# A change to a kernel

A Trainium2 kernel in raw Bass. Each change is traced through the code before it is run; then its result is given, and at the end why.

## The inputs

From the reference program:

~~~python
D_MODEL = 1024
BATCH = 1
SEQ = 1024
DEPTH = 1
GRID_W = 64
CTX_LEN = 256
HY_WIDTH = D_MODEL // 4
NA_HEAD_DIM = 64
NA_WIDTH = D_MODEL // 2
NA_HEADS = NA_WIDTH // NA_HEAD_DIM
LRU_WIDTH = D_MODEL // 4
LRU_BLOCKS = 4
MIX_WIDTH = HY_WIDTH + NA_WIDTH + LRU_WIDTH
IN_WIDTH = 3 * HY_WIDTH + 3 * NA_WIDTH + 2 * LRU_WIDTH
HY_ORDER = 2
HY_SHORT_CONV = 3
HY_BANDS = 16
HY_EMB = 2 * HY_BANDS + 1
HY_FILTER_HIDDEN = 64
HY_FAST_DECAY = 0.3
HY_SLOW_DECAY = 1.5
HY_DECAY_TARGET = 1e-2
NA_WIN_ROWS = 8
NA_WIN_COLS = 16
NA_COL_BLOCK = 16
NA_KEY_COLS = 32
LRU_CONV = 4
LRU_C = 8.0
D_FF = -(-8 * D_MODEL // (3 * 256)) * 256
RMS_EPS = 1e-6
NEG_INF = -1e30
kernel_name = 'hybrid_hyena_natten_rglru_diffusion_block'
~~~

The reference program's inputs, by name, type and shape:

~~~text
x: float32 [1, 1024, 1024]
c: float32 [1, 1024]
ctx: float32 [1, 256, 1024]
c_ctx: float32 [1024]
ada_w: float32 [1, 1024, 6144]
ada_b: float32 [1, 6144]
g_mix_pre: float32 [1, 1024]
g_mix_post: float32 [1, 1024]
g_ffn_pre: float32 [1, 1024]
g_ffn_post: float32 [1, 1024]
w_in: float32 [1, 1024, 2816]
w_out: float32 [1, 1024, 1024]
hy_conv_w: float32 [1, 3, 768]
hy_conv_b: float32 [1, 768]
hy_f_w1: float32 [1, 33, 64]
hy_f_b1: float32 [1, 64]
hy_f_w2: float32 [1, 64, 64]
hy_f_b2: float32 [1, 64]
hy_f_w3: float32 [1, 64, 1024]
hy_f_freq: float32 [1, 2, 64]
hy_bias: float32 [1, 2, 256]
na_rpb: float32 [1, 8, 15, 31]
lru_conv_w: float32 [1, 4, 256]
lru_conv_b: float32 [1, 256]
lru_wa: float32 [1, 2, 4, 64, 64]
lru_ba: float32 [1, 2, 256]
lru_wi: float32 [1, 2, 4, 64, 64]
lru_bi: float32 [1, 2, 256]
lru_lam: float32 [1, 2, 256]
ffn_w_gu: float32 [1, 1024, 5632]
ffn_w_down: float32 [1, 2816, 1024]
~~~

## The kernel

This version passes the check below. Parts that the changes do not touch are left out, as marked.

~~~python
import math
from contextlib import ExitStack
import numpy as np
import concourse.bass as bass
from concourse import mybir
F32 = mybir.dt.float32
F32R = mybir.dt.float32r
ALU = mybir.AluOpType
ACT = mybir.ActivationFunctionType
AX = mybir.AxisListType.X
ds = bass.ds
P = 128
D = 1024
SEQ = 1024
CTX = 256
KT = D // P
HALF = 512
GRID_W = 64
ROWS = SEQ // GRID_W
HY = D // 4
# ... lines 21 to 33 left out
RAD = 8
GRP = P // RAD
NG = P // GRP
# ... lines 37 to 42 left out
    for fi in range(2, len(FEATS)):
        out += [(fi, a, z) for a, z in (THIRDS if 10 <= fi < 18 else HALVES)]
    return out
JOBS = lat_jobs()
# ... lines 47 to 58 stand in the diff
    ang = np.pi * ((i[:, None] * (2 * i[None, :] + 1)) % 512) / 256
    c1 = np.stack([np.cos(ang), -np.sin(ang)], 1)
    mf = np.zeros((GRP, P, P))
# ... lines 62 to 73 stand in the diff
        q, G = g // GRP, g % GRP
        for b in range(RAD):
            for part in range(2):
                row, src = 32 * (b % 4) + part * GRP + gi, q * 16 + part * 8 + b
                for ri in range(2):
                    m2[row, grp, b // 4, ri, gi * RAD:(gi + 1) * RAD] = mf[G, src, ri * 64 + q * RAD:ri * 64 + (q + 1) * RAD]
    c1g = c1.reshape(P, 2, NG, GRP).transpose(0, 2, 1, 3)
# ... lines 81 to 88 stand in the diff
    z = np.concatenate([tt[:, None], np.cos(ang), np.sin(ang)], 1).astype(np.float32).T
    deltas = np.abs(np.linspace(math.log(1e-2) / 0.3, math.log(1e-2) / 1.5, HY, dtype=np.float32))
    decay = np.exp(-tt[:, None] * deltas[None, :]).astype(np.float32)
    mask = []
    for rb, kind, _ in TABLES:
# ... lines 94 to 101 left out
        ok = (ok_r[:, :, None] & ok_c[:, None, :]).reshape(P, 3, 4, w).transpose(0, 1, 3, 2)
        mask.append(np.where(ok, 0.0, NEG).reshape(P, KROWS * w))
    mask = np.concatenate(mask, 1)
    return {
# ... lines 106 to 113 stand in the diff
    }
KROWS = 12
KIND_COLS = ((0, 24), (8, 32), (40, 24))
BLOCK_COLS = (0, 8, 24, 40)
TABLES = ((0, 1, False), (0, 0, True), (0, 2, True), (1, 0, False), (1, 2, False), (1, 1, True))
# ... lines 119 to 130 left out
def program(nc, A, out):
    ctx = ExitStack()
    with ctx:
        base = 16512
        def at(name, off, shape, dt=F32):
            return nc.alloc_sbuf_tensor_at(name, [P] + list(shape), dt, offset=base + off)
        def sem(name):
            return ctx.enter_context(nc.semaphore(name))
        P_HY, P_Q, P_KV, P_XG, H_, S_, SM = 24576, 49152, 65536, 116736, 124928, 157696, 206848
# ... lines 140 to 143 left out
        p_hy = at("p_hy", P_HY, [6, SEQ])
# ... lines 145 to 156 left out
        c1g = at("c1g", 114688, [NG, 2 * GRP])
# ... lines 158 to 176 left out
        m2 = at("m2", 98304, [NG, 2, 2, P])
# ... lines 178 to 182 left out
        V_ = P_KV + 20480
        l_u = [at("l_u0", V_, [ALL]), at("l_u1", V_ + 5120, [ALL])]
        l_r = [at("l_r0", P_KV, [ALL]), at("l_r1", V_ + 10240, [ALL])]
        l_i = [at("l_i0", P_KV + 5120, [ALL]), at("l_i1", V_ + 15360, [ALL])]
        l_a = [at("l_a0", P_KV + 10240, [ALL]), at("l_a1", P_Q, [ALL])]
        l_h = at("l_h", P_Q + 5120, [ALL])
# ... lines 189 to 204 stand in the diff
        qh = [at("qh0", H_ + 18432, [8, P], F32R), at("qh1", H_ + 10240, [8, P], F32R)]
        ql = [at("ql0", H_ + 22528, [8, P], F32R), at("ql1", H_ + 14336, [8, P], F32R)]
# ... lines 207 to 209 left out
        tb = [at("tb0", S_ + 36864, [T_COLS]), at("tb1", V_, [T_COLS])]
# ... lines 211 to 241 left out
        ident = small("ident", [P])
# ... lines 243 to 262 left out
        ps = ctx.enter_context(nc.psum_tensor("ps", [P, 8, 512], F32))
        raw_ld = [sem("raw_ld0"), sem("raw_ld1")]
        hi_done, lo_done, job_done, acc_free = sem("hi_done"), sem("lo_done"), sem("job_done"), sem("acc_free")
        ada_ld = [sem("ada_ld0"), sem("ada_ld1")]
        mix_ld = [sem(f"mix_ld{q}") for q in range(4)]
        id_ld, colc_ps, ada_mm, arow_ok, k_e, k_inv, k_max = [sem(n) for n in ("id_ld", "colc_ps", "ada_mm", "arow_ok", "k_e", "k_inv", "k_max")]
        mod_done, mod_rd = sem("mod_done"), sem("mod_rd")
        nrm_ok, kh_ok = [sem(n) for n in ("nrm_ok", "kh_ok")]
        ks_out = [sem(f"ks_out{r}") for r in range(4)]
        spec = nc.dram_tensor("spec", (2, NG, P, 2, HY), F32, kind="Internal").ap()
        lraw_ld = [sem("lraw_ld0"), sem("lraw_ld1")]
# ... lines 274 to 282 stand in the diff
        dchain = sem("dchain")
        achain = sem("achain")
        cols_ps, cols_ok = sem("cols_ps"), sem("cols_ok")
        silt_ok, sil_ok, silp_ok = sem("silt_ok"), sem("sil_ok"), sem("silp_ok")
        f_ps, f_arg, f_sin = sem("f_ps"), sem("f_arg"), sem("f_sin")
        k_ps, k_abs, k_eo, k_sum = [sem("k_" + n) for n in ("ps", "abs", "eo", "sum")]
        amix_ok = sem("amix_ok")
        x_sq, x_rs, x_sqrt, x_n, x_tp, x_mod, x_hi, x_lo = [sem("x_" + n) for n in ("sq", "rs", "sqrt", "n", "tp", "mod", "hi", "lo")]
        lw_ld, l_conv, l_gp, l_gate, l_dve, l_act, l_done, lam_a, lam_d = [
            sem(n) for n in ("lw_ld", "l_conv", "l_gp", "l_gate", "l_dve", "l_act", "l_done", "lam_a", "lam_d")]
        c_ok, c_tp, c_ev, z_ok, z_tp, z_ev = [sem(n) for n in ("c_ok", "c_tp", "c_ev", "z_ok", "z_tp", "z_ev")]
        mask_ld, rz_ok, rz_ld, rp_ld, rs_ld, v_tp, v_ev, kl_ok, t_ok, qk_done, mx_ok, exp_ok, t_done, pt_a, pv_done, ot_free, modp, tz_ok = [
            sem(n) for n in ("mask_ld", "rz_ok", "rz_ld", "rp_ld", "rs_ld", "v_tp", "v_ev", "kl_ok", "t_ok", "qk_done",
                             "mx_ok", "exp_ok", "t_done", "pt_a", "pv_done", "ot_free", "modp", "tz_ok")]
        g_ld = [sem("g_ld0"), sem("g_ld1")]
        rpad = nc.dram_tensor("rpad", (HEADS, BIAS_R, BIAS_C), F32, kind="Internal").ap()
        rskew = nc.dram_tensor("rskew", (HEADS, 16, BIAS_R, 32), F32, kind="Internal").ap()
        m_ld, n_sum, o_ea = sem("m_ld"), sem("n_sum"), sem("o_ea")
        m_hi, m_lo, xr_ld, gates_ok, n_sq, n_ps, n_var, n_sqrt, n_fin, n_tp, n_x1, n_h, n_hh, n_hl, bst_ok, f_mm = [
            sem(n) for n in ("m_hi", "m_lo", "xr_ld", "gates_ok", "n_sq", "n_ps", "n_var", "n_sqrt", "n_fin",
                             "n_tp", "n_x1", "n_h", "n_hh", "n_hl", "bst_ok", "f_mm")]
        g_tanh, g_a, g_ah, g_al, dn_done, dn_free, y_ok = [
            sem(n) for n in ("g_tanh", "g_a", "g_ah", "g_al", "dn_done", "dn_free", "y_ok")]
        o_tp, o_ev, st_out = sem("o_tp"), sem("o_ev"), [sem("st_out0"), sem("st_out1")]
        block = ctx.enter_context(nc.Block())
        w_in = A["w_in"][0].rearrange("(k p) n -> p k n", p=P)
        w_out = A["w_out"][0].rearrange("(k p) n -> p k n", p=P)
        w_gu = A["ffn_w_gu"][0].rearrange("(k p) n -> p k n", p=P)
        w_dn = A["ffn_w_down"][0].rearrange("(k p) n -> p k n", p=P)
# ... lines 312 to 317 stand in the diff
            src = (mix_hy[:, k] if k < 2 else p_q[:, k - 2] if k < 6 else p_xg[:, k - 6])
            return src[:, HS[h]]
        def lat_pieces(j):
            fi, a, z = JOBS[j]
# ... lines 322 to 334 left out
            row, end = max(a - CTX, 0) // GRID_W, (z - CTX) // GRID_W
# ... lines 336 to 347 left out
        def z_view(ap, q):
            return ap.rearrange("p c (h q n) -> p h q c n", h=2, q=4)[:, :, q]
# ... lines 350 to 358 left out
        def _(sp):
# ... lines 360 to 387 left out
            def ada_dma(dst, q, n, src, landed):
                if n is not None:
                    sp.wait_ge(mod_rd, n)
                sp.dma_start(dst[:, q, :].rearrange("p (k n) -> p k n", n=P), src).then_inc(landed[q], 16)
# ... lines 392 to 396 left out
            for q in range(4):
# ... lines 398 to 400 left out
                if q == 1:
                    sp.dma_start(c1g[:].rearrange("p a n -> p (a n)"), A["c1g"]).then_inc(k_tab, 16)
                    sp.dma_start(m2[:].rearrange("p a b c n -> p (a b c n)"), A["m2"]).then_inc(k_tab, 16)
            sp.dma_start(hrow[0:1, :], A["hy_bias"].rearrange("a o c -> a (o c)")).then_inc(hrow_ld, 16)
# ... lines 405 to 409 left out
            sp.dma_start(rpad[:, 4:19, 8:39], A["na_rpb"][0]).then_inc(rp_ld, 16)
# ... lines 411 to 413 left out
            for n in range(2 * NG):
                g, ri = n // 2, n % 2
                sp.wait_ge(kv_ok, n + 1)
                for o in range(2):
                    sp.dma_start(spec[o, g, :, ri, :], kev[:, n % 4, o * HY:(o + 1) * HY]).then_inc(ks_out[n % 4], 16)
            for r in range(4):
                sp.wait_ge(ks_out[r], 128)
            for g, name in enumerate(("lru_wa", "lru_wi")):
                for d in range(2):
                    for c in range(2):
                        for e in range(2):
                            sp.dma_start(l_w[64 * e:64 * e + 64, g * 4 + d * 2 + c, :], A[name][0, d, 2 * c + e]).then_inc(lw_ld, 16)
# ... lines 426 to 456 stand in the diff
                        sp.dma_start(gt[hp % 2][16 * r:16 * r + 16, e].rearrange("p m k -> p (m k)"),
                                     rskew[2 * hp + e, :, 7 - r:23 - r, :].rearrange("c m k -> c (m k)")).then_inc(g_ld[hp % 2], 16)
# ... lines 459 to 461 left out
            sp.wait_ge(ljob, len(JOBS))
            sp.dma_start(mask[:], A["mask"]).then_inc(mask_ld, 16)
# ... lines 464 to 515 left out
        def _(act):
# ... lines 517 to 618 left out
            def lat_split(fi):
# ... lines 620 to 623 left out
                act.activation(w_hi[:, b, :], raw[:, b, :], ACT.Copy).then_inc(lhi, 1)
            def lat_out(j):
                act.wait_ge(ljob, j + 1)
# ... lines 627 to 633 stand in the diff
                if q == 0:
                    act.wait_ge(lam_d, 2)
                if q >= 2:
                    act.wait_ge(l_done, q - 1)
                for g, dst in ((0, l_r[b]), (1, l_i[b])):
                    for part, (o0, w) in enumerate(PARTS):
                        act.wait_ge(l_gp, (q * 2 + g) * 3 + part + 1)
                        act.activation(dst[:, o0:o0 + w], ps[:, 2 + g * 3 + part, 0:w], ACT.Tanh, scale=0.5,
                                       bias=hbias[:, g * 4 + d * 2 + c:g * 4 + d * 2 + c + 1]).then_inc(l_gate, 1)
            def lru_decay(q, acts):
                c, d, b = q // 2, q % 2, q % 2
                act.wait_ge(l_gate, q * 6 + 6)
# ... lines 646 to 653 left out
                act.activation(l_q[:], l_q[:], ACT.Tanh, scale=0.7978845608028654).then_inc(l_act, 1)
            def channels_in(c):
# ... lines 656 to 671 stand in the diff
            lat_split(1)
# ... lines 673 to 681 stand in the diff
                    lat_split(fi + 1)
                if j == 7:
# ... lines 684 to 693 stand in the diff
                    lru_decay(1, 2)
                if j == 10:
# ... lines 696 to 700 left out
                    lru_gates(3)
                if j == 14:
# ... lines 703 to 714 stand in the diff
                b = hp % 2
                if hp >= 2:
                    act.wait_ge(qk_done, 8 * (hp - 1))
                act.activation(kh[b][:], p_kv[:, hp, :], ACT.Copy)
                for rb in range(2):
                    ins = act.activation(qh[b][:, 4 * rb:4 * rb + 4].rearrange("p b (r c) -> p b r c", c=16), by_block(p_q[:, hp, :], rb), ACT.Copy)
                ins.then_inc(kh_ok, 1)
            for r in range(2):
                act.wait_ge(lfree[r], 27)
            key_heads(0)
            for g in range(0, 18, 2):
                act.wait_ge(v_tp, g + 1)
                dst, src = value_tiles(g)
                act.activation(dst, src, ACT.Copy).then_inc(v_ev, 1)
            for n in range(33):
                if n < 32:
                    kind = BLOCKS_Q[n % 8][2]
                    L = BLOCKS_Q[n % 8][3] + CTX
# ... lines 733 to 736 left out
                if n >= 1:
# ... lines 738 to 744 left out
                    act.activation(pT[:, u % 2, :, 4, :], ps[:, 6, 0:256].rearrange("p (a b) -> p a b", b=P), ACT.Copy).then_inc(pt_a, 1)
# ... lines 746 to 748 left out
            def mix_heads(h, hi):
                for k in range(KT):
                    act.activation(hi[:, k, :], mix_src(k, h), ACT.Copy).then_inc(m_hi, 1)
# ... lines 752 to 819 left out
        def _(pool):
# ... lines 821 to 858 left out
            def bias_table(hp, kind):
                rb, cols, _ = TABLES[kind]
# ... lines 861 to 885 left out
            def mix_rests(h, ks, hi, lo):
                for k in ks:
                    pool.wait_ge(m_hi, KT * h + k + 1)
                    pool.tensor_tensor(lo[:, k, :], mix_src(k, h), hi[:, k, :].bitcast(F32), ALU.subtract).then_inc(m_lo, 1)
            def h2_rests(h, ks):
                for k in ks:
                    pool.wait_ge(n_hh, KT * h + k + 1)
                    pool.tensor_tensor(hb_lo[:, k, :], sq[:, k % 2, :], hb_hi[:, k, :].bitcast(F32), ALU.subtract).then_inc(n_hl, 1)
# ... lines 894 to 920 left out
        def _(dve):
            class Chain:
                def __init__(self):
                    self.n, self.i, self.per = 0, None, 0
                def __call__(self, ins):
# ... lines 926 to 931 stand in the diff
                    assert self.n - self.start == self.per, (self.n - self.start, self.per)
                    self.n, self.i = self.start + self.per * times, None
            link = Chain()
            def evac(i, J, dst, scale=1.0):
                dve.wait_ge(job_done, J + 1)
                dve.tensor_scalar(dst, i, scale, None, ALU.mult).then_inc(acc_free, 1)
            for _ in range(2):
                dve.nop().then_inc(acc_free, 1)
                dve.nop().then_inc(dn_free, 1)
                dve.nop().then_inc(mod_done, 1)
# ... lines 942 to 957 left out
            dve.nop().then_inc(k_e, 1)
# ... lines 959 to 1063 left out
            def lru_conv(c):
# ... lines 1065 to 1072 left out
                for k, sh in ((0, -2), (1, -1), (3, 1)):
                    for a, z in ((0, CTX), (CTX, ALL)):
                        lo, hi = (a - sh, z) if sh < 0 else (a, z - sh)
# ... lines 1076 to 1078 left out
            def lru_inner(c):
                dve.wait_ge(lfree[0], 4 + c)
                dve.wait_ge(lfree[1], 4 + c)
# ... lines 1082 to 1085 left out
                dve.nop().then_inc(l_dve, 1)
# ... lines 1087 to 1092 left out
            def lru_forward(q):
                link(dve.tensor_tensor_scan(l_h[:], l_a[0][:], l_i[0][:], 0.0, ALU.mult, ALU.add))
                dve.nop().then_inc(l_done, 1)
# ... lines 1096 to 1100 left out
            def lru_join(q, acts):
# ... lines 1102 to 1106 left out
                dve.nop().then_inc(l_done, 1)
            def short_conv(c):
                dve.wait_ge(lfree[1], 6 + c)
                x, y = p_hy[:, c, :], conv[:, c % 2, :]
                w = lambda k: colB[:, 6 * k + c:6 * k + c + 1]
                if c >= 2:
                    dve.wait_ge(c_tp, c - 1)
                link(dve.tensor_scalar(y, x, w(1), colB[:, 18 + c:19 + c], ALU.mult, ALU.add))
# ... lines 1115 to 1170 stand in the diff
                    hp, (rb, cb, kind, L, _) = n // 8, BLOCKS_Q[n % 8]
                    at0 = T_AT[kind] if TABLES[kind][2] else T_AT[kind] - CTX
# ... lines 1173 to 1191 left out
            dve.nop().then_inc(modp, 1)
# ... lines 1193 to 1195 left out
            for k in range(5):
                dve.wait_ge(m_hi, k + 1)
                dve.tensor_tensor(hb_lo[:, k, :], mix_src(k, 0), hb_hi[:, k, :].bitcast(F32), ALU.subtract).then_inc(m_ld, 1)
# ... lines 1199 to 1310 left out
        def _(pe):
# ... lines 1312 to 1420 left out
            def lat_job(j):
                fi, a, z = JOBS[j]
                b = fi % 2
                dst = ps[:, j % 2, 0:z - a]
                if j >= 2:
                    pe.wait_ge(lfree[j % 2], j // 2)
# ... lines 1427 to 1436 left out
            def lru_gates(q):
                c, d = q // 2, q % 2
                pe.wait_ge(l_conv, c + 1)
                for g in range(2):
                    for part, (o0, w_) in enumerate(((0, 256), (256, 512), (768, 512))):
                        if q:
                            pe.wait_ge(l_gate, (q - 1) * 6 + g * 3 + part + 1)
                        for e in range(2):
                            ee = slice(64 * e, 64 * e + 64)
                            ins = pe.matmul(ps[ee, 2 + g * 3 + part, 0:w_], l_w[ee, g * 4 + d * 2 + c, :], l_u[c][ee, o0:o0 + w_],
                                            start=True, stop=True)
# ... lines 1448 to 1542 stand in the diff
                if g >= 4:
                    pe.wait_ge(v_ed if g % 2 else v_ev, g // 2 - 1)
                for j in range(4):
# ... lines 1546 to 1549 left out
                        n = 4 * w
                    else:
# ... lines 1552 to 1557 stand in the diff
            def scores(n):
                hp, (rb, cb, kind, L, local_first) = n // 8, BLOCKS_Q[n % 8]
# ... lines 1560 to 1565 left out
                for i, (q_, k_) in enumerate(((qh[b], kh[b]), (qh[b], kl[b]), (ql[b], kh[b]))):
                    for part in range(2):
                        for e in range(2):
                            hh = slice(64 * e, 64 * e + 64)
                            if part == 0:
                                rhs = k_[hh, CTX + 256 * rb:CTX + 256 * rb + KROWS * GRID_W].rearrange("p (g k) -> p g k", g=3)[:, :, 4 * BLOCK_COLS[cb]:4 * (BLOCK_COLS[cb] + w)]
                                dst = ps[:, 2 * e, 512 - L:512] if local_first else ps[:, 2 * e + 1, 0:L]
                            else:
                                rhs = k_[hh, 0:CTX]
                                dst = ps[:, 2 * e + 1, 0:CTX] if local_first else ps[:, 2 * e, 512 - CTX:512]
# ... lines 1576 to 1719 left out
~~~

## The check

Each version is built for the chip and then run in the instruction-level simulator with its race detector on. The run must end, and the outputs must be finite and agree with the reference within bounds. A version can fail by a data race, a semaphore race, a deadlock, NaN or inf, wrong values, a read of memory that it has not written, or a refusal by the build. The simulator fills memory that was never written with NaN and refuses most reads of bytes that still belong to an earlier tile.

## Change 1, to the kernel above

~~~diff
--- before.py
+++ after.py
@@ -47,12 +47,12 @@
 FIRST = [min(j for j, job in enumerate(JOBS) if job[0] == fi) for fi in range(len(FEATS))]
 LAST = [max(j for j, job in enumerate(JOBS) if job[0] == fi) for fi in range(len(FEATS))]
 GATES_AFTER = {6: 0, 7: 1, 11: 2, 13: 3}
-FFT_AT = (23, 34)
-def fft_step(j):
-    for o in range(2):
-        if FFT_AT[o] <= j < FFT_AT[o] + 10:
-            return o, j - FFT_AT[o]
-    return None
+PAIRS = ((0, 4), (2, 6), (1, 5), (3, 7))
+FORWARD_AT = {23: (0, 0), 24: (0, 1), 38: (1, 0), 39: (1, 1)}
+INVERSE_AT = {35: (0, 0), 36: (0, 1), 50: (1, 0), 51: (1, 1)}
+TURN_AT = {22: (0, 1), 25: (2, 3), 41: (4, 5)}
+ACT_ONLY = 20
+RSQ2 = math.sqrt(0.5)
 def host_tables():
     t = np.arange(SEQ)
     i = np.arange(P)
@@ -62,12 +62,12 @@
     for g in range(P):
         q, G = g // GRP, g % GRP
         for j in range(RAD):
-            f, sign = (g + 256 * j, 1.0) if j < 4 else (255 - g + 256 * (j - 4), -1.0)
+            f, sign = (g + 256 * j, 1.0) if j < 4 else (255 - g + 256 * (7 - j), -1.0)
             for b in range(RAD):
                 psi = np.pi * ((b * (2 * f + 1)) % 4096) / 2048
                 zre, zim, row = q * 16 + b, q * 16 + 8 + b, q * RAD + j
                 mf[G, zre, row], mf[G, zim, row] = np.cos(psi), sign * np.sin(psi)
-                mf[G, zre, 64 + row], mf[G, zim, 64 + row] = -np.sin(psi), sign * np.cos(psi)
+                mf[G, zre, 64 + row], mf[G, zim, 64 + row] = -sign * np.sin(psi), np.cos(psi)
     m2 = np.zeros((P, NG, 2, 2, P))
     for g in range(P):
         grp, gi = g // GRP, g % GRP
@@ -81,8 +81,12 @@
     selc = np.zeros((P, 2))
     for r in range(4):
         selc[32 * r, 0], selc[32 * r + 1, 1] = 1.0, 1.0
-    mi2 = m2.transpose(4, 1, 3, 2, 0)
-    c1ig = np.tile(c1.reshape(P, 2, NG, GRP).transpose(1, 3, 2, 0).reshape(2 * GRP, NG, P), (4, 1, 1))
+    a = np.arange(P)
+    th = np.stack([np.pi * (((8 * a[:, None] + b) * (2 * a[None, :] + 1)) % 4096) / 2048 for b in range(RAD)])
+    ftab = np.stack([np.cos(th), -np.sin(th)], 2)
+    order = [b for pair in PAIRS for b in pair]
+    itab = ftab.transpose(3, 0, 2, 1)[:, order]
+    ftab = ftab.transpose(1, 0, 2, 3)[:, order]
     tt = t.astype(np.float32) / np.float32(SEQ)
     bands = np.arange(1, 17, dtype=np.float32)
     ang = np.float32(2 * math.pi) * tt[:, None] * bands[None, :]
@@ -106,8 +110,8 @@
         "m2": np.ascontiguousarray(m2.reshape(P, NG * 4 * P).astype(np.float32)),
         "c1g": np.ascontiguousarray(c1g.reshape(P, NG * 2 * GRP).astype(np.float32)),
         "selc": np.ascontiguousarray(selc.astype(np.float32)),
-        "mi2": np.ascontiguousarray(mi2.reshape(P, NG * 4 * P).astype(np.float32)),
-        "c1ig": np.ascontiguousarray(c1ig.reshape(P, NG * P).astype(np.float32)), "zfeat": np.ascontiguousarray(z),
+        "ftab": np.ascontiguousarray(ftab.reshape(P, RAD * 2 * P).astype(np.float32)),
+        "itab": np.ascontiguousarray(itab.reshape(P, RAD * 2 * P).astype(np.float32)), "zfeat": np.ascontiguousarray(z),
         "decay": np.ascontiguousarray(decay.reshape(P, KT, HY)),
         "mask": np.ascontiguousarray(mask.astype(np.float32)), "ident": np.eye(P, dtype=np.float32),
         "ones": np.ones((P, P), np.float32),
@@ -189,16 +193,11 @@
         l_q = at("l_q", P_Q + 10240, [SEQ])
         l_w = at("l_w", P_Q + 14336, [8, 64])
         conv = at("conv", 98304, [2, SEQ])
-        kspec = at("kspec", P_Q, [2, 2, HY])
-        m2s = at("m2s", P_Q + 4096, [2, 2, 2, P])
-        mis = at("mis", P_Q + 8192, [2, 2, 2, P])
-        zs = at("zs", P_Q + 12288, [2, HY])
-        yf = at("yf", P_Q + 14336, [2, HY])
         XR_ = P_KV + 40960
-        prod = at("prod", XR_, [2, HY])
-        wf = at("wf", XR_ + 2048, [2 * HY])
-        c1f = at("c1f", XR_ + 4096, [NG, 2 * GRP])
-        c1ig = at("c1ig", XR_ + 5120, [NG, P])
+        fx = at("fx", P_HY, [90, HY])
+        tabs = at("tabs", XR_ + 2048, [4, 2, P])
+        kf0 = [at("kf0", V_, [6, 2, HY]), at("kf0b", XR_ + 6144, [2, 2, HY])]
+        kf1 = at("kf1", P_Q, [RAD, 2, HY])
         mix_hy = at("mix_hy", P_HY, [2, SEQ])
         kh = [at("kh0", 0, [ALL], F32R), at("kh1", H_, [ALL], F32R)]
         kl = [at("kl0", 5120, [ALL], F32R), at("kl1", H_ + 5120, [ALL], F32R)]
@@ -274,9 +273,8 @@
         lfree = [sem("lfree0"), sem("lfree1")]
         lhi, llo, ljob, x_r, k_bias, hrow_ld, v_ed = [sem(n) for n in ("lhi", "llo", "ljob", "x_r", "k_bias", "hrow_ld", "v_ed")]
         k_tab, k_s1, k_zs, kv_ps, kv_ok, k_acc = [sem(n) for n in ("k_tab", "k_s1", "k_zs", "kv_ps", "kv_ok", "k_acc")]
-        h_tab, f1_ps, f1_ev, f2_ps, p_ok, i1_ps, i1_ev, i2_ps = [
-            sem(n) for n in ("h_tab", "f1_ps", "f1_ev", "f2_ps", "p_ok", "i1_ps", "i1_ev", "i2_ps")]
-        kspec_ld, m2_ld, mi_ld = [[sem(f"{n}{r}") for r in range(2)] for n in ("kspec_ld", "m2_ld", "mi_ld")]
+        f1_ps, f1_cp, f1_ev, p_ok, v_ok, i2_ps, tab_ld = [sem(n) for n in ("f1_ps", "f1_cp", "f1_ev", "p_ok", "v_ok", "i2_ps", "tab_ld")]
+        kspec_ld = [sem("kspec_ld0"), sem("kspec_ld1")]
         par_ld, flt_ld, dec_ld = sem("par_ld"), sem("flt_ld"), sem("dec_ld")
         x_ld = [sem(f"x_ld{r}") for r in range(4)]
         xs_ld = [sem("xs_ld0"), sem("xs_ld1")]
@@ -312,6 +310,18 @@
         ada = A["ada_w"][0].rearrange("(k p) n -> p k n", p=P)
         x_tok = A["x"][0]
         c_tok = A["ctx"][0]
+        V_ROWS = {}
+        def rows(r):
+            lo, hi = min(r), max(r)
+            ap = fx[:, lo:hi + 1:hi - lo, :]
+            return ap if r[0] == lo else ap[:, ::-1, :]
+        def first_rows(o):
+            first, second = (0, 8) if o else (24, 32)
+            lists = {}
+            for i, (x, y) in enumerate(PAIRS):
+                r = (first if i < 2 else second) + 4 * (i % 2)
+                lists[x], lists[y] = (r, r + 1), (r + 2, r + 3)
+            return lists
         TILES = [(c_tok, t) for t in range(2)] + [(x_tok, t) for t in range(KT)]
         HS = [slice(0, HALF), slice(HALF, SEQ)]
         def mix_src(k, h):
@@ -426,31 +436,34 @@
             for fi in range(2, 10):
                 lat_raw(fi)
             sp.wait_ge(l_conv, 2)
-            sp.dma_start(c1f[:].rearrange("p a n -> p (a n)"), A["c1g"]).then_inc(h_tab, 16)
-            sp.dma_start(c1ig[:].rearrange("p a n -> p (a n)"), A["c1ig"]).then_inc(h_tab, 16)
             def fft_tables(n):
-                o, g = n // NG, n % NG
-                if n >= 2:
-                    sp.wait_ge(f2_ps, n - 1)
-                sp.dma_start(m2s[:, n % 2].rearrange("p a b c -> p (a b c)"), A["m2"][:, g * 4 * P:(g + 1) * 4 * P]).then_inc(m2_ld[n % 2], 16)
-                if n >= 2:
-                    sp.wait_ge(p_ok, n - 1)
-                sp.dma_start(kspec[:, n % 2], spec[o, g]).then_inc(kspec_ld[n % 2], 16)
-                if n >= 2:
-                    sp.wait_ge(i1_ps, n - 1)
-                sp.dma_start(mis[:, n % 2].rearrange("p a b c -> p (a b c)"), A["mi2"][:, g * 4 * P:(g + 1) * 4 * P]).then_inc(mi_ld[n % 2], 16)
+                o, part = n // 4, n % 4
+                src = A["ftab" if part < 2 else "itab"]
+                sp.dma_start(tabs[:].rearrange("p b r n -> p (b r n)"), src[:, (part % 2) * 8 * P:(part % 2 + 1) * 8 * P]).then_inc(tab_ld, 16)
+            def fft_filter(o):
+                by_turn = spec[o].rearrange("n (g j) r c -> j (n g) r c", j=RAD)
+                for j in range(RAD):
+                    dst = kf1[:, j] if o else kf0[0][:, j] if j < 6 else kf0[1][:, j - 6]
+                    sp.dma_start(dst, by_turn[j]).then_inc(kspec_ld[o], 16)
             sp.wait_ge(l_done, 4)
             fft_tables(0)
-            fft_tables(1)
             lat_raw(10)
             lat_raw(11)
+            fft_filter(0)
             for j in range(FIRST[10], len(JOBS)):
                 fi = JOBS[j][0]
                 if j == FIRST[fi] and fi + 2 < len(FEATS):
                     lat_raw(fi + 2)
-                at = fft_step(j)
-                if at and 1 <= at[1] <= 8 and at[0] * NG + at[1] + 1 < 2 * NG:
-                    fft_tables(at[0] * NG + at[1] + 1)
+                if j in FORWARD_AT:
+                    o, part = FORWARD_AT[j]
+                    sp.wait_ge(f1_ps, 4 * o + 2 * part + 2)
+                    fft_tables(4 * o + part + 1)
+                if j in INVERSE_AT and j != max(INVERSE_AT):
+                    o, part = INVERSE_AT[j]
+                    sp.wait_ge(i2_ps, 4 * o + 2 * part + 2)
+                    fft_tables(4 * o + part + 3)
+                    if part:
+                        fft_filter(1)
             def bias_dma(hp):
                 for e in range(2):
                     for r in range(8):
@@ -627,7 +640,7 @@
                 pieces = lat_pieces(j)
                 for i, (dst, src, scale) in enumerate(pieces):
                     ins = act.activation(dst, src, ACT.Copy, scale=scale)
-                ins.then_inc(lfree[1], 1)
+                ins.then_inc(lfree[j % 2], 1)
             PARTS = ((0, 256), (256, 512), (768, 512))
             def lru_gates(q):
                 c, d, b = q // 2, q % 2, q % 2
@@ -656,16 +669,10 @@
                 act.wait_ge(c_tp, c + 1)
                 act.activation(p_hy[:, c, :], ps[:, 4 + 2 * (c % 2):6 + 2 * (c % 2), :].rearrange("p a n -> p (a n)"),
                                ACT.Copy).then_inc(c_ev, 1)
-            def rows_in(n):
-                act.wait_ge(f1_ps, n + 1)
-                if n:
-                    act.wait_ge(f2_ps, n)
-                act.activation(zs[:].rearrange("p h c -> p (h c)"), ps[:, 2, :], ACT.Copy).then_inc(f1_ev, 1)
-            def rows_back(n):
-                act.wait_ge(i1_ps, n + 1)
-                if n:
-                    act.wait_ge(i2_ps, n)
-                act.activation(wf[:], ps[:, 2, :], ACT.Copy).then_inc(i1_ev, 1)
+            def second_in(o, i):
+                act.wait_ge(f1_ps, 4 * o + (4 if o and i == 2 else i + 1))
+                act.activation(rows(first_rows(o)[PAIRS[i][1]]), ps[:, 3 + (2 * i) % 6, :].rearrange("p (r c) -> p r c", r=2),
+                               ACT.Copy).then_inc(f1_cp, 1)
             act.wait_ge(mod_done, 18)
             act.wait_ge(x_sq, 10)
             lat_split(0)
@@ -673,9 +680,13 @@
             tile_head(8)
             tile_head(9)
             for j in range(len(JOBS)):
-                fi, at = JOBS[j][0], fft_step(j)
-                if at and at[1] < NG:
-                    rows_in(at[0] * NG + at[1])
+                fi = JOBS[j][0]
+                for c in TURN_AT.get(j, ()):
+                    channels_in(c)
+                if j in FORWARD_AT:
+                    o, part = FORWARD_AT[j]
+                    second_in(o, 2 * part)
+                    second_in(o, 2 * part + 1)
                 if j == 5:
                     lat_split(2)
                 elif j >= 6 and j == FIRST[fi] and fi + 1 < len(FEATS):
@@ -684,10 +695,14 @@
                     lru_gates(0)
                 if j == 9:
                     lru_gates(1)
-                if j % 2:
+                if j % 2 or j >= ACT_ONLY:
+                    if j == FIRST[14]:
+                        act.wait_ge(p_ok, 1)
+                    if j == FIRST[16]:
+                        act.wait_ge(c_tp, 6)
+                    if j == FIRST[18]:
+                        act.wait_ge(p_ok, 2)
                     lat_out(j)
-                if at and 1 <= at[1] <= NG:
-                    rows_back(at[0] * NG + at[1] - 1)
                 if j == 7:
                     lru_decay(0, 0)
                 if j == 9:
@@ -703,12 +718,6 @@
                     lru_decay(3, 7)
                 if j == 16:
                     lru_gelu(1)
-                if j in (21, 22):
-                    for c in range(2 * (j - 21), 2 * (j - 21) + 2):
-                        channels_in(c)
-                if j == 33:
-                    channels_in(4)
-                    channels_in(5)
             def by_block(ap, rb):
                 return ap[:, rb * HALF:(rb + 1) * HALF].rearrange("p (r b c) -> p b r c", b=4, c=16)
             def key_heads(hp):
@@ -926,6 +935,9 @@
                     ins.then_inc(dchain, 1)
                     self.n += 1
                     dve.wait_ge(dchain, self.n if self.i is None else self.i * self.per + self.n)
+                def mark(self, ins):
+                    ins.then_inc(dchain, 1)
+                    self.n += 1
                 def loop(self, i, per):
                     self.i, self.per, self.start = i, per, self.n
                 def end(self, times):
@@ -1115,56 +1127,148 @@
                 link(dve.scalar_tensor_tensor(y[:, 1:SEQ], x[:, 0:SEQ - 1], w(0), y[:, 1:SEQ], ALU.mult, ALU.add))
                 link(dve.scalar_tensor_tensor(y[:, 0:SEQ - 1], x[:, 1:SEQ], w(2), y[:, 0:SEQ - 1], ALU.mult, ALU.add))
                 dve.nop().then_inc(c_ok, 1)
-            def spectrum(n):
-                dve.wait_ge(f2_ps, n + 1)
-                dve.wait_ge(kspec_ld[n % 2], 16 * (n // 2 + 1))
-                if n:
-                    dve.wait_ge(i1_ps, n)
-                u = ps[:, 3, :].rearrange("p (a c) -> p a c", a=2)
-                link(dve.tensor_tensor(prod[:], u, kspec[:, n % 2], ALU.mult))
-                link(dve.tensor_tensor(yf[:, 0, :], prod[:, 0, :], prod[:, 1, :], ALU.subtract))
-                for x in range(2):
-                    ins = dve.tensor_tensor(prod[:, x, :], u[:, x, :], kspec[:, n % 2, 1 - x, :], ALU.mult)
-                link(ins)
-                dve.tensor_tensor(yf[:, 1, :], prod[:, 0, :], prod[:, 1, :], ALU.add).then_inc(p_ok, 1)
+            swap = lambda r: (r[1], r[0])
+            def lag():
+                dve.wait_ge(dchain, link.n - 1)
+            def both(out, a, b, op):
+                lag()
+                link.mark(dve.tensor_tensor(rows(out), rows(a), rows(b), op))
+            def first_stage(o, lists):
+                for part in range(2):
+                    for op in (ALU.add, ALU.subtract):
+                        for i in (2 * part, 2 * part + 1):
+                            x, y = PAIRS[i]
+                            dve.wait_ge(f1_cp, 4 * o + i + 1)
+                            lag()
+                            link.mark(dve.tensor_tensor(rows(lists[x if op == ALU.add else y]), ps[:, 2 + (2 * i) % 6, :].rearrange("p (r c) -> p r c", r=2),
+                                                        rows(lists[y]), op))
+                    lag()
+                    dve.nop().then_inc(f1_ev, 1)
+                    dve.wait_ge(dchain, link.n)
+                    dve.nop().then_inc(f1_ev, 1)
+            def later_stages(x, free, sign, signal=None):
+                u_of = (lambda a, b: (a[0], b[1])) if sign < 0 else (lambda a, b: (b[0], a[1]))
+                v_of = (lambda a, b: (b[0], a[1])) if sign < 0 else (lambda a, b: (a[0], b[1]))
+                a0, a1, a2, a3, d0, d1, d2, d3 = (x[k] for k in range(8))
+                e0, A0, e1 = free
+                both(e0, a0, a2, ALU.add)
+                both(A0, d0, swap(d2), ALU.add)
+                both(e1, a1, a3, ALU.add)
+                f0, B0, g = a2, d0, a3
+                both(f0, a0, a2, ALU.subtract)
+                both(B0, d0, swap(d2), ALU.subtract)
+                both(g, a1, a3, ALU.subtract)
+                A1, B1 = a0, d2
+                both(A1, d1, swap(d3), ALU.add)
+                both(B1, d1, swap(d3), ALU.subtract)
+                u0, v0, p, q = u_of(A0, B0), v_of(A0, B0), u_of(A1, B1), v_of(A1, B1)
+                y0, y4, A, B, S, R = a1, e0, d1, f0, d3, e1
+                both(y0, e0, e1, ALU.add)
+                both(A, f0, swap(g), ALU.add)
+                both(y4, e0, e1, ALU.subtract)
+                both(S, (p[0], q[0]), (p[1], q[1]), ALU.add)
+                lag()
+                if signal:
+                    dve.nop().then_inc(signal, 1)
+                if sign < 0:
+                    both(R, (p[1], q[0]), (p[0], q[1]), ALU.subtract)
+                    rp, rq = (S[0], R[0]), (R[1], S[1])
+                else:
+                    both(R, (p[0], q[1]), (p[1], q[0]), ALU.subtract)
+                    rp, rq = (R[0], S[0]), (S[1], R[1])
+                both(B, f0, swap(g), ALU.subtract)
+                y2, y6 = u_of(A, B), v_of(A, B)
+                y1, y7, y5, y3 = a0, d2, u0, v0
+                for n, (out, r, c, base) in enumerate(((y1, rp, RSQ2, u0), (y7, rq, RSQ2, v0), (y5, rp, -RSQ2, u0), (y3, rq, -RSQ2, v0))):
+                    lag()
+                    if n == 1 and signal:
+                        dve.nop().then_inc(signal, 1)
+                    link.mark(dve.scalar_tensor_tensor(rows(out), rows(r), c, rows(base), ALU.mult, ALU.add))
+                if signal:
+                    dve.wait_ge(dchain, link.n)
+                    dve.nop().then_inc(signal, 1)
+                return (y0, y1, y2, y3, y4, y5, y6, y7), (g, S, R)
+            def by_filter(o, w, free):
+                f, t, f2 = free
+                def products(j):
+                    k = kf1[:, j] if o else kf0[0][:, j] if j < 6 else kf0[1][:, j - 6]
+                    lag()
+                    link.mark(dve.tensor_tensor(rows((f, f2)[j % 2]), rows(w[j]), k, ALU.mult))
+                def cross(j):
+                    k = kf1[:, j] if o else kf0[0][:, j] if j < 6 else kf0[1][:, j - 6]
+                    lag()
+                    link.mark(dve.tensor_tensor(rows(t), rows(w[j]), k[:, ::-1, :], ALU.mult))
+                def sums(j):
+                    (re, im), m = w[j], (f, f2)[j % 2]
+                    lag()
+                    link.mark(dve.tensor_tensor(fx[:, im, :], fx[:, t[0], :], fx[:, t[1], :], ALU.add))
+                    lag()
+                    link.mark(dve.tensor_tensor(fx[:, re, :], fx[:, m[0], :], fx[:, m[1], :], ALU.subtract))
+                dve.wait_ge(kspec_ld[o], 16 * RAD)
+                products(0)
+                for j in range(RAD):
+                    cross(j)
+                    if j + 1 < RAD:
+                        products(j + 1)
+                    sums(j)
+                dve.wait_ge(dchain, link.n)
+                dve.nop().then_inc(p_ok, 1)
+            def halves(x, free):
+                s = [free[0], free[1], free[2], x[0]]
+                for half in range(2):
+                    for i in (2 * half, 2 * half + 1):
+                        both(s[i], x[PAIRS[i][0]], x[PAIRS[i][1]], ALU.add)
+                    for i in (2 * half, 2 * half + 1):
+                        both(x[PAIRS[i][1]], x[PAIRS[i][0]], x[PAIRS[i][1]], ALU.subtract)
+                out = list(x)
+                for i in range(4):
+                    out[PAIRS[i][0]] = s[i]
+                return out, (x[PAIRS[1][0]], x[PAIRS[2][0]], x[PAIRS[3][0]])
+            def convolve(o):
+                lists = first_rows(o)
+                first_stage(o, lists)
+                w, free = later_stages(lists, ((80, 81), (86, 87), (88, 89)) if o else ((80, 81), (0, 1), (2, 3)), -1)
+                by_filter(o, w, free)
+                y, free = halves(w, free)
+                V_ROWS[o], _ = later_stages(y, free, 1, v_ok)
             def gate(o):
-                dve.wait_ge(i2_ps, NG * (o + 1))
                 if o:
                     dve.wait_ge(c_ev, 6)
                 else:
                     dve.wait_ge(c_ev, 4)
-                for q in range(4):
-                    dve.tensor_tensor(z_view(p_hy[:, 0:2, :], q), ps[:, 4 + q, :].rearrange("p (h c n) -> p h c n", h=2, n=P),
-                                      z_view(p_hy[:, 2 + 2 * o:4 + 2 * o, :], q), ALU.mult).then_inc(z_ok, 1)
+                x = p_hy[:, 2 + 2 * o:4 + 2 * o, :]
+                for i, (q, _) in enumerate(PAIRS):
+                    dve.wait_ge(i2_ps, 4 * o + i + 1)
+                    dve.tensor_tensor(z_view(x, q), ps[:, 4 + q, :].rearrange("p (h c n) -> p h c n", h=2, n=P),
+                                      z_view(x, q), ALU.mult).then_inc(z_ok, 1)
             after = {4: lambda: lru_conv(0), 6: lambda: lru_conv(1),
                      8: lambda: (lru_inner(0), lru_input(0, 2)), 10: lambda: lru_forward(0),
                      12: lambda: (lru_input(1, 4), lru_backward(1)),
                      14: lambda: (lru_join(1, 5), lru_inner(1)),
                      16: lambda: (lru_input(2, 7), lru_forward(2)),
                      18: lambda: (lru_input(3, 9), lru_backward(3), lru_join(3, 10)),
-                     20: lambda: (short_conv(0), short_conv(1)), 22: lambda: (short_conv(2), short_conv(3)),
-                     26: lambda: short_conv(4), 28: lambda: short_conv(5)}
-            for j in range(len(JOBS)):
-                at = fft_step(j)
-                if at and 1 <= at[1] <= NG:
-                    spectrum(at[0] * NG + at[1] - 1)
+                     }
+            for j in range(ACT_ONLY):
                 if j % 2 == 0:
                     lat_out(j)
                 if j in after:
                     after[j]()
-                if j == FFT_AT[0] + 9:
-                    gate(0)
-                if j == FFT_AT[1] + 9:
-                    gate(1)
-                if j == 46:
-                    for c in range(2):
-                        dve.wait_ge(z_tp, c + 1)
-                        dve.tensor_copy(mix_hy[:, c, :].rearrange("p (a b) -> p b a", b=RAD),
-                                        ps[:, 4 + 2 * c:6 + 2 * c, :].rearrange("p x (b a) -> p (x b) a", a=P)).then_inc(z_ev, 1)
+            for c in range(4):
+                short_conv(c)
+            convolve(0)
+            short_conv(4)
+            gate(0)
+            short_conv(5)
+            convolve(1)
+            gate(1)
             for g in range(1, 18, 2):
                 dve.wait_ge(v_tp, g + 1)
                 dst, src = value_tiles(g)
                 dve.tensor_copy(dst, src).then_inc(v_ed, 1)
+            for c in range(2):
+                dve.wait_ge(z_tp, c + 1)
+                dve.tensor_copy(mix_hy[:, c, :].rearrange("p (a b) -> p b a", b=RAD),
+                                ps[:, 4 + 2 * c:6 + 2 * c, :].rearrange("p x (b a) -> p (x b) a", a=P)).then_inc(z_ev, 1)
             dve.wait_ge(tz_ok, 2)
             for n in range(34):
                 if n < 32:
@@ -1448,95 +1552,56 @@
                         ins.then_inc(l_gp, 1)
             def turn_channels(c):
                 pe.wait_ge(c_ok, c + 1)
-                if c in (2, 3):
-                    pe.wait_ge(c_ev, c - 1)
-                if c >= 4:
-                    pe.wait_ge(z_ok, 4)
+                if c == 2:
+                    pe.wait_ge(f1_ev, 3)
+                if c == 4:
+                    pe.wait_ge(f1_ev, 7)
                 for t in range(RAD):
                     bank = 4 + 2 * (c % 2) + t // 4
                     ins = pe.transpose(ps[:, bank, (t % 4) * P:(t % 4 + 1) * P], conv[:, c % 2, t::RAD], ident[:])
                 ins.then_inc(c_tp, 1)
-            def forward_one(n):
-                g = n % NG
-                if n == 0:
-                    pe.wait_ge(c_ev, 2)
-                    pe.wait_ge(h_tab, 32)
-                elif n == NG:
-                    pe.wait_ge(z_ok, 4)
-                    pe.wait_ge(i1_ev, n)
-                elif g == 1:
-                    pe.wait_ge(f1_ev, n)
-                else:
-                    pe.wait_ge(i1_ev, n - 1)
-                for b in range(RAD):
-                    ins = pe.matmul(ps[32 * (b % 4):32 * (b % 4) + 32, 2, (b // 4) * HY:(b // 4 + 1) * HY], c1f[:, g, :],
-                                    p_hy[:, 0:2, b * P:(b + 1) * P], start=True, stop=True)
-                ins.then_inc(f1_ps, 1)
-            def forward_two(n):
-                pe.wait_ge(f1_ev, n + 1)
-                pe.wait_ge(m2_ld[n % 2], 16 * (n // 2 + 1))
-                if n:
-                    pe.wait_ge(p_ok, n)
-                for ri in range(2):
-                    for half in range(2):
-                        ins = pe.matmul(ps[:, 3, ri * HY:(ri + 1) * HY], m2s[:, n % 2, half, ri, :], zs[:, half, :],
-                                        start=half == 0, stop=half == 1)
-                ins.then_inc(f2_ps, 1)
-            def inverse_one(n):
-                pe.wait_ge(p_ok, n + 1)
-                pe.wait_ge(mi_ld[n % 2], 16 * (n // 2 + 1))
-                if n % NG < NG - 1:
-                    pe.wait_ge(f1_ev, n + 2)
-                else:
-                    pe.wait_ge(i1_ev, n)
-                for half in range(2):
-                    for ri in range(2):
-                        ins = pe.matmul(ps[:, 2, half * HY:(half + 1) * HY], mis[:, n % 2, ri, half, :], yf[:, ri, :],
-                                        start=ri == 0, stop=ri == 1)
-                ins.then_inc(i1_ps, 1)
-            def inverse_two(n):
-                g = n % NG
-                pe.wait_ge(i1_ev, n + 1)
-                if g == 0:
-                    pe.wait_ge(c_ev, 4 if n == 0 else 6)
-                for q in range(4):
-                    qq = slice(32 * q, 32 * q + 32)
-                    ins = pe.matmul(ps[:, 4 + q, :], c1ig[qq, g, :], wf[qq, :], start=g == 0, stop=g == NG - 1)
-                ins.then_inc(i2_ps, 1)
+            def forward(o, part):
+                pe.wait_ge(tab_ld, 16 * (4 * o + part + 1))
+                for i in (2 * part, 2 * part + 1):
+                    if i == 0:
+                        if o:
+                            pe.wait_ge(z_ok, 4)
+                        else:
+                            pe.wait_ge(c_ev, 2)
+                    if i == 3:
+                        pe.wait_ge(f1_ev, 4 * o + 1)
+                    for e, b in enumerate(PAIRS[i]):
+                        for r in range(2):
+                            ins = pe.matmul(ps[:, 2 + (2 * i) % 6 + e, r * HY:(r + 1) * HY], tabs[:, 2 * (i % 2) + e, r, :],
+                                            p_hy[:, 2 * o:2 * o + 2, b * P:(b + 1) * P], start=True, stop=True)
+                    ins.then_inc(f1_ps, 1)
+            def inverse(o, part, v):
+                pe.wait_ge(tab_ld, 16 * (4 * o + part + 3))
+                pe.wait_ge(c_ev, 6 if o else 4)
+                for i in (2 * part, 2 * part + 1):
+                    pe.wait_ge(v_ok, 3 * o + min(i, 2) + 1)
+                    for e, b in enumerate(PAIRS[i]):
+                        for r in range(2):
+                            ins = pe.matmul(ps[:, 4 + b % 4, e * HY:(e + 1) * HY], tabs[:, 2 * (i % 2) + e, r, :], fx[:, v[b][r], :],
+                                            start=r == 0, stop=r == 1)
+                    ins.then_inc(i2_ps, 1)
             pe.wait_ge(kv_ok, 2 * NG)
             for j in range(len(JOBS)):
-                at = fft_step(j)
-                if at:
-                    o, st = at
-                    if 1 <= st <= NG:
-                        forward_two(o * NG + st - 1)
-                    if st < NG:
-                        forward_one(o * NG + st)
+                if j in TURN_AT:
+                    if j == min(TURN_AT):
+                        pe.wait_ge(l_gate, 24)
+                    for c in TURN_AT[j]:
+                        turn_channels(c)
+                if j in FORWARD_AT:
+                    forward(*FORWARD_AT[j])
+                if j in INVERSE_AT:
+                    o, part = INVERSE_AT[j]
+                    inverse(o, part, V_ROWS[o])
                 lat_job(j)
-                if at:
-                    if st >= 2:
-                        inverse_two(o * NG + st - 2)
-                    if 1 <= st <= NG:
-                        inverse_one(o * NG + st - 1)
                 if j in GATES_AFTER:
                     if j == 6:
                         pe.wait_ge(lw_ld, 256)
                     lru_gates(GATES_AFTER[j])
-                if j == 21:
-                    pe.wait_ge(l_gate, 24)
-                    turn_channels(0)
-                    turn_channels(1)
-                if j in (22, 23):
-                    turn_channels(j - 20)
-                if j == 33:
-                    turn_channels(4)
-                    turn_channels(5)
-                if j == 44:
-                    pe.wait_ge(z_ok, 8)
-                    for c in range(2):
-                        for t in range(RAD):
-                            ins = pe.transpose(ps[:, 4 + 2 * c + t // 4, (t % 4) * P:(t % 4 + 1) * P], p_hy[:, c, t * P:(t + 1) * P], ident[:])
-                        ins.then_inc(z_tp, 1)
             for r in range(2):
                 pe.wait_ge(lfree[r], 27)
             for g in range(18):
@@ -1552,6 +1617,11 @@
                         src, n = p_kv[:, 4 + 2 * (g - 16) + j // 2, (j % 2) * P:(j % 2 + 1) * P], P
                     ins = pe.transpose(ps[0:n, g % 4, j * P:(j + 1) * P], src, ident[:])
                 ins.then_inc(v_tp, 1)
+            pe.wait_ge(z_ok, 8)
+            for c in range(2):
+                for t in range(RAD):
+                    ins = pe.transpose(ps[:, 4 + 2 * c + t // 4, (t % 4) * P:(t % 4 + 1) * P], p_hy[:, 4 + c, t * P:(t + 1) * P], ident[:])
+                ins.then_inc(z_tp, 1)
             pe.wait_ge(v_ev, 9)
             pe.wait_ge(v_ed, 9)
             pe.wait_ge(z_ev, 2)
~~~

### Trace

1. Hunks in diff order.
 - Constants: `PAIRS`, `FORWARD_AT`, `INVERSE_AT`, `TURN_AT` and `ACT_ONLY = 20` replace `fft_step`.
 - Host tables: `mf` re-signed for j >= 4, and `ftab`/`itab` replace `mi2`/`c1ig`.
 - SBUF: `fx` [90, 256], `tabs`, `kf0` and `kf1` replace the old FFT buffers.
 - Semaphores: `f1_cp`, `v_ok`, `tab_ld` and a two-entry `kspec_ld` are added.
 - Helpers: `rows` and `first_rows`.
 - SP: `fft_tables` and `fft_filter`.
 - ACT: `lfree[j % 2]`, `second_in`, and all jobs from 20.
 - DVE: `mark`, `lag`, `first_stage`, `later_stages`, `by_filter`, `halves`, `convolve`, `gate`.
 - PE: `turn_channels`, `forward`, `inverse`, with the z transposes moved after the value tiles.

2. Tables. Is the new `mf` sign consistent with a radix-8 turn? For frequency g+256j the phase over b is 2*pi*b*j/8. For j >= 4 the real-signal mirror is 2047-g-256j = 255-g+256*(7-j), conjugated. conj((zre - i*zim)(cos - i*sin)) has imaginary part zre*sin + zim*cos, which is `-sign * np.sin(psi), np.cos(psi)` at sign = -1. It agrees.

3. Space. Row k of `fx` starts at 24576 + 1024k and the last row ends at 116736 = `P_XG`. `kf1` is rows 24-39, `kf0[0]` rows 60-71, `conv` rows 72-79, `tabs` rows 82-85 and `kf0b` rows 86-89. Convolution 0 uses rows 24-39, 80, 81 and 0-3. Convolution 1 uses rows 0-15, 80, 81 and 86-89. Neither set meets `tabs`. In convolution 1, `p_hy[:,2:4]` (rows 8-15) is the PE source; the copy for i = 2 waits `f1_ps` 8, so every read of it is over.

4. Filter DMA. In `"n (g j) r c -> j (n g) r c"` the g stride is 8*512 = 4096 and 16 of them make 65536, equal to the n stride, so the merge is regular. Convolution 0's load follows `l_done` 4. Convolution 1's load into rows 24-39 follows `i2_ps` 4, after the inverse has read its rows.

5. PSUM. Forward pairs use banks 2/3, 4/5, 6/7, 2/3. Pair 3 waits `f1_ev` 1, sent when all but the last of add0, add1, sub0, sub1 are complete, so pair 0's bank is read out. Its ACT half is covered by `f1_cp`. Turns 2 and 3 wait `f1_ev` 3, which covers banks 4-7. `inverse` waits `c_ev` 4 or 6. These close.

6. Deadlock. Is ACT's wait for `c_tp` 6 at job 40 circular, with PE turning at job 41? `lfree` 27 each gives 54 jobs, so feature 16 starts at 40. PE's job 40 needs only job 38 freed. The turn at 41 then needs `f1_ev` 7, which rests on ACT copies made at job 39, and `c_ok` 6, which DVE signals before `convolve(1)`. No cycle. Table loads: SP sends parts 1 and 2 at jobs 23 and 24, then 3 and 4 at 35 and 36; PE asks for counts 16, 32, 48, 64 and 80 in that order.

7. The new DVE ordering. `lag()` is `dve.wait_ge(dchain, link.n - 1)`, and `mark` adds one to `dchain` and to `link.n` without waiting. So each operation starts with everything complete except the operation immediately before it. The rule to test: no operation may read or overwrite what its direct predecessor wrote, nor overwrite what that predecessor read. The Trainium skill's VectorE page says the DRAIN does not make a same-engine read-after-write safe, and that a semaphore or one intervening operation removes the stale read.

8. `first_stage`: add0, add1, sub0, sub1. sub0 rewrites `lists[y]` of pair 0 and its predecessor is pair 1's add. Closed.

9. `later_stages`, by hand: e0, A0, e1, f0 (in a2), B0 (in d0), g (in a3), A1 (in a0), B1 (in d2), y0, A, y4, S, R, B, y1, y7, y5, y3. y0 reads e0 and e1, with B1 directly before. A reads f0 and g, after y0. S reads A1/B1, after y4. R goes into e1, last read by y4, with S between. y1 reads R, with B between. y5 rewrites u0, with y7 between. No direct dependence. The first `v_ok` leaves with y4 complete, the second with B complete, the third after a full wait. The butterflies also match: u0 = d0 - i*d2 is (A0[0], B0[1]) for sign < 0, and R and S give the 45-degree products.

10. `by_filter`, first trip j = 0. `products(0)` writes f. `cross(0)` writes t. `products(1)` writes f2. `sums(0)` does `fx[:, im] = fx[:, t[0]] + fx[:, t[1]]`; its predecessor is `products(1)`, so its `lag()` covers `cross(0)`. The `re` subtraction reads f, complete long before. `cross(1)` rewrites t, whose reader was two back. Closed.

11. Middle trip j = 3: `cross(3)`, `products(4)` into f, `sums(3)` reading t and f2. Again one product lies between cross and sum. f was last read by `sums(2)`'s `re`, with `cross(3)` between. Closed.

12. Last trip j = 7: `cross(7)` writes t. `if j + 1 < RAD` is 8 < 8, false, so no product is issued. `sums(7)` comes next. Let N be `link.n` after `cross(7)`'s mark. The `lag()` in `sums(7)` waits for `dchain` >= N - 1, met when `sums(6)`'s last subtraction completes; `cross(7)` is the N-th increment. The add `fx[:, t[0], :] + fx[:, t[1], :]` then reads both rows that `cross(7)` writes. Is anything else between them? Nothing: no `link`, nop or other wait. The `dve.wait_ge(dchain, link.n)` comes after the loop, too late. This is a read-after-write with no ordering, present in `convolve(0)` and again in `convolve(1)`.

13. Could issue order supply it? The cited page measures stale reads between consecutive VectorE operations without a semaphore, so no.

14. `halves`: adds then subtractions in twos, each separated by the other pair; s[3] reuses `x[0]`, last read two operations back. The entry follows a full wait. `gate` waits `i2_ps` 4*o+i+1 with bank 4+q for q = 0, 2, 1, 3, matching `inverse`. The final transposes read `p_hy[:, 4 + c]`, where `gate(1)` leaves z. No further fault.

15. Weighing. Tables, rows, banks and semaphore counts hold together. The one fault is the drained tail of the software pipeline in `by_filter`: at j = 7 the sum follows `cross(7)` directly under a wait that lags by one. It does not depend on a schedule, since the needed wait is never issued, and the first occurrence is in `convolve(0)`. The forecast is that the race detector reports unordered write and read of the t rows on the Vector engine.

Verdict before the run: it fails with a data race (chance of passing: 5 in 100).

### Result

The version failed with a data race.

~~~text
RaceCondition: Single-core race (core 0)
READ(fx_105) without proper synchronization with prior op WRITE(fx_105) which is DVE instruction #243, but this READ is only synchronized with DVE instructions through #242.
Prior Instruction I-3085 : DVE TensorTensor wait:S[dchain]>=172 out=[dt.float32@fx_105_set+9728:[[23040, 128], [1, 512]]] in=[dt.float32@fx_105_set+7680:[[23040, 128], [1, 512]], dt.float32@kf0b_108_set+768:[[1024, 128], [-256, 2], [1, 256]]] op=AluOpType.mult  update:S[dchain]++1
Current Instruction I-3087 : DVE TensorTensor wait:S[dchain]>=173 out=[dt.float32@fx_105_set+7936:[[23040, 128], [1, 256]]] in=[dt.float32@fx_105_set+9728:[[23040, 128], [1, 256]], dt.float32@fx_105_set+9984:[[23040, 128], [1, 256]]] op=AluOpType.add  update:S[dchain]++1
~~~

## Trying a fix

Step 12 found it. I-3085 is `cross(7)`, held by `dchain` >= 172 and itself increment 174; I-3087 is the add of `sums(7)`, waiting only for 173. Element offset 9728 is row 38 of `fx`, the first t row.

~~~diff
--- before.py
+++ after.py
@@ -1211,4 +1211,6 @@
                     if j + 1 < RAD:
                         products(j + 1)
+                    else:
+                        dve.wait_ge(dchain, link.n)
                     sums(j)
                 dve.wait_ge(dchain, link.n)
~~~

At j = 7 the new wait requires `cross(7)` itself, so both t rows are written and its read of `w[7]` is over before the add overwrites row `im`. No increment is added, so every count stays, and the awaited one is already issued, so no deadlock follows. The other lagged sequences recount with one operation between dependents. The risk is a second fault in code that the stopped run never reached, such as `convolve(1)`, the inverse or the final transposes. Chance of passing: 86 in 100.

The patched version passed the check.

The pass confirms that the one wait for the full `link.n` at j = 7 removes the reported race in both convolutions. It does not confirm the timing on a chip, where the patched version was not run. It cures the fault: the first sum of the last trip waits for `cross(7)`, once per convolution, and every other lagged wait stays. The same wait at the head of `sums` for the last j would serve as well.

## Why change 1 failed

The rule is that, under waits that lag by one, an operation may not read rows which its direct predecessor writes unless a wait or an explicit drain covers that predecessor. Here the printed message shows it: the read is synchronized only through #242 and #243 writes the rows; for the chip, the Trainium skill's VectorE page says that a semaphore or one intervening operation removes the stale read. Before the change, `spectrum` put the last product before each sum or difference through `link`, which waits for the full count. That page measured stale reads on trn2 of a just-written tail; this pair on a chip is not run.

The trace in hindsight. The forecast was right, and step 12 decided it. Step 14 is false in one count: "last read two operations back". The order is add0, add1, sub0, sub1, add2, add3; `x[0]` is last read by sub0 and rewritten by add3, three operations back, so that reuse is still ordered. Step 1 is false in one item: it lists a two-entry `kspec_ld` as added, but the old semaphore list already made `kspec_ld` with `for r in range(2)`; the change keeps it and drops `m2_ld` and `mi_ld`. Step 6 takes job 40 from a job list whose opening lines are left out. The pass of the patched version settles, for the simulator, the row, bank, table and deadlock doubts of steps 2 to 6, 8 to 11 and 14.

To carry over. When full waits between Vector operations become waits that lag by one, run the software-pipelined loop's last trip by hand. Where the filler operation is skipped, producer and consumer become neighbours and need a full wait or an explicit drain.
